# A change to a kernel

A Trainium2 kernel in Tile. Each change is traced through the code before it is run; then its result is given, and at the end why.

## The inputs

From the reference program:

~~~python
D_MODEL = 1024
BATCH = 1
SEQ = 2048
DEPTH = 1
D_MIX = D_MODEL
MLA_HEADS = 8
MLA_NOPE = 64
MLA_ROPE = 32
MLA_V = 64
MLA_WIDTH = MLA_HEADS * MLA_V
Q_LORA = 256
KV_LORA = 128
ROPE_THETA = 10000.0
Q_BLOCK = 128
CHUNK = 128
G_HEADS = 8
G_WIDTH = D_MIX - MLA_WIDTH
G_HEAD_DIM = G_WIDTH // G_HEADS
D_IN = Q_LORA + KV_LORA + MLA_ROPE + MLA_WIDTH + 3 * G_WIDTH
DN_ALPHA = (2.0 * DEPTH) ** 0.25
DN_BETA = (8.0 * DEPTH) ** -0.25
EPS = 1e-5
kernel_name = "hybrid_mla_gmlp_parallel_deepnorm"
_first_inputs = setup_inputs
_narrow_inputs = setup_inputs
~~~

The reference program's inputs, by name, type and shape:

~~~text
x: float32 [1, 2048, 1024]
positions: int32 [1, 2048]
w_in: float32 [1024, 2464]
q_norm_g: float32 [256]
w_uq: float32 [256, 768]
kv_norm_g: float32 [128]
w_ukv: float32 [128, 1024]
sgu_norm_g: float32 [512]
sgu_norm_b: float32 [512]
w_spatial: float32 [8, 128, 128]
b_spatial: float32 [8, 128]
w_out: float32 [1024, 1024]
ln_g: float32 [1024]
ln_b: float32 [1024]
~~~

## The kernel

This version passes the check below.

~~~python
import math
from contextlib import ExitStack
import concourse.bass as bass
import concourse.tile as tile
from concourse import bass_utils, mybir
from concourse.masks import make_identity
from concourse._compat import with_exitstack
F32 = mybir.dt.float32
F32R = mybir.dt.float32r
BF16 = mybir.dt.bfloat16
I32 = mybir.dt.int32
AF = mybir.ActivationFunctionType
ALU = mybir.AluOpType
AX = mybir.AxisListType
P = 128
S = 2048
D = 1024
KT = D // P
H = 8
NOPE, ROPE, DV = 64, 32, 64
DQK = NOPE + ROPE
QL, KVL = 256, 128
GW = 512
NB = S // P
NT = S // 512
EPS = 1e-5
ALPHA = 2.0 ** 0.25
SCALE = 1.0 / math.sqrt(DQK)
NEG = -1e30
RND = 12582912.0
INV_FREQ = [1.0, 0.5623413324356079, 0.3162277638912201, 0.17782793939113617,
            0.10000000149011612, 0.05623412877321243, 0.03162277862429619,
            0.017782794311642647, 0.009999999776482582, 0.005623413249850273,
            0.003162277862429619, 0.0017782794311642647, 0.0010000000474974513,
            0.000562341301701963, 0.0003162277862429619, 0.00017782794020604342]
def _inv_two_pi_parts(n):
    from fractions import Fraction
    rest = Fraction(15915494309189533576888376337251436203445964574046, 10 ** 50)
    parts = []
    for _ in range(n):
        e = math.floor(math.log2(float(rest)))
        q = Fraction(2) ** (e - 10)
        k = int(rest / q)
        parts.append(float(k * q))
        rest -= k * q
    return parts
@with_exitstack
def hybrid_layer_kernel(ctx: ExitStack, tc: tile.TileContext, xT, x, pos, w_feat, w_v, w_c,
                        w_uq, w_uk, w_uv, g_c, sgu_g, sgu_b, w_spT, b_sp,
                        w_out, ln_g, ln_b, out):
    nc = tc.nc
    act, dve, pool, pe, sp = nc.scalar, nc.vector, nc.gpsimd, nc.tensor, nc.sync
    PSUM = bass.MemoryType.PSUM
    def block_order(qt):
        diag, n, order = [4 * qt, 4 * qt + 1, 4 * qt + 2], 4 * qt // 3, []
        for i in range(3):
            order += range(i * n, (i + 1) * n if i < 2 else 4 * qt)
            order.append(diag[i])
        return order
    SLAG, VLAG, CLAG = 2, 3, 2
    SKEW, DEFER = 4, 6
    YSTART, VLATE, VSTEP = 6, 12, 2
    sb = ctx.enter_context(tc.tile_pool(name="sb", bufs=1))
    dram = ctx.enter_context(tc.tile_pool(name="dram", bufs=1, space=bass.MemoryType.DRAM))
    ps_a = ctx.enter_context(tc.tile_pool(name="ps_a", bufs=4, space=PSUM))
    ps_b = ctx.enter_context(tc.tile_pool(name="ps_b", bufs=2, space=PSUM))
    ps_c = ctx.enter_context(tc.tile_pool(name="ps_c", bufs=2, space=PSUM))
    za_d = dram.tile([4, P, S], F32, name="za_d")
    ob_d = dram.tile([4, P, S], F32, name="ob_d")
    oa_d = dram.tile([4, P, S], F32, name="oa_d")
    qn_d = dram.tile([2, 4, P, S], F32, name="qn_d")
    qr_d = dram.tile([2, 2, P, S], F32, name="qr_d")
    kr_d = dram.tile([2, ROPE, S], F32, name="kr_d")
    l_d = dram.tile([H, NT, 512], F32, name="l_d")
    r_d = dram.tile([H, NT, 512], F32, name="r_d")
    h_d = dram.tile([4, P, D], F32, name="h_d")
    def f(ap):
        return ap.bitcast(F32)
    def sub(eng, out_, a, b):
        eng.tensor_tensor(out=out_, in0=a, in1=b, op=ALU.subtract)
    def bank_a():
        return ps_a.tile([P, 512], F32, name="bank_a")
    def bank_b():
        return ps_b.tile([P, 512], F32, name="bank_b")
    def bank_c():
        return ps_c.tile([P, 512], F32, name="bank_c")
    def newton(y, v, t):
        dve.tensor_tensor(out=t, in0=y, in1=y, op=ALU.mult)
        dve.scalar_tensor_tensor(out=t, in0=t, scalar=-0.5, in1=v, op0=ALU.mult, op1=ALU.mult)
        dve.scalar_tensor_tensor(out=y, in0=t, scalar=1.5, in1=y, op0=ALU.add, op1=ALU.mult)
    def rsqrt(y, v, t):
        yi, ti = y.bitcast(I32), t.bitcast(I32)
        dve.tensor_scalar(out=ti, in0=v.bitcast(I32), scalar1=1, scalar2=None,
                          op0=ALU.logical_shift_right)
        dve.tensor_scalar(out=yi, in0=ti, scalar1=-1.0, scalar2=float(0x5F3759DF),
                          op0=ALU.mult, op1=ALU.add)
        for _ in range(3):
            newton(y, v, t)
    ident = sb.tile([P, P], F32, name="ident")
    ident16 = sb.tile([P, P], BF16, name="ident16")
    mask16 = sb.tile([P, 3, P], BF16, name="mask16")
    zo = sb.tile([P, 192], F32R, name="zo")
    ckv = sb.tile([P, 2, S], F32R, name="ckv")
    cos_t = sb.tile([P, NB, 16], F32, name="cos_t")
    sin_t = sb.tile([P, NB, 16], F32, name="sin_t")
    ring = sb.tile([P, 6 * 2048], F32R, name="ring")
    xbuf = sb.tile([P, 4 * 4096], F32R, name="xbuf")
    def area16(shape, dt, name):
        return sb.tile(shape, dt, name=name, tag="area16")
    def area12(shape, name):
        return sb.tile(shape, F32R, name=name, tag="area12")
    def raw2k(shape):
        return sb.tile(shape, F32, name="raw", tag="raw", bufs=5)
    def consts_early():
        make_identity(nc, ident)
        make_identity(nc, ident16)
        pool.memset(mask16, 0.0)
        pool.memset(mask16[:, 0, :], NEG)
        pool.affine_select(out=mask16[:, 1, :], in_=mask16[:, 1, :], pattern=[[1, P]],
                           compare_op=ALU.is_ge, fill=NEG, base=0, channel_multiplier=-1)
        pool.affine_select(out=mask16[:, 2, :], in_=mask16[:, 2, :], pattern=[[-1, P]],
                           compare_op=ALU.is_ge, fill=NEG, base=0, channel_multiplier=1)
        pool.memset(f(zo[:, 0:64]), 0.0)
        pool.memset(f(zo[:, 64:128]), 1.0)
        pool.memset(f(zo[:, 128:192]), 0.0)
    pools = {}
    att = {"ph": [xbuf[:, 10240 + i * 512:10752 + i * 512] for i in range(4)]}
    def t2_tile(shape, dt, name, bufs):
        return pools["t2"].tile(shape, dt, name=name, tag=name, bufs=bufs)
    def load_kv_w():
        wkv = att["wkv"] = area12([P, 2, 2, 512], "wkv")
        for i, src in enumerate((w_uk, w_uv)):
            raw = raw2k([P, 512])
            sp.dma_start(out=raw, in_=src)
            act.copy(out=wkv[:, i, 0], in_=raw)
            sub(dve, wkv[:, i, 1], raw, f(wkv[:, i, 0]))
    kt = [ring[0:DQK + 1, i * 4096:(i + 1) * 4096].rearrange("p (c s) -> p c s", c=2) for i in range(3)]
    q1 = xbuf[0:DQK + 1, 12288:16384].rearrange("p (c s) -> p c s", c=2)
    zo_ = [zo[:, 0:128], zo[:, 64:192]]
    def qs_(h):
        return q1 if h % 2 else att["q0"][0:DQK + 1]
    def q_alloc():
        att["q0"] = area16([P, 2, S], F32R, "q0")
    vt = xbuf[:, 0:NB * 640].rearrange("p (g b n) -> p b g n", b=NB, g=2)
    vt5 = xbuf[:, 0:NB * 640].rearrange("p (g b c d) -> p b g c d", b=NB, g=2, d=64)
    def kslot(h):
        return kt[h % 3]
    def k_init(i):
        for c in range(2):
            sp.dma_start(out=f(kt[i][NOPE:DQK, c, :]), in_=kr_d[c])
        pool.memset(f(kt[i][DQK:DQK + 1, 0, :]), 1.0)
    def v_init(b):
        pool.memset(f(vt[:, b, :, 128:192]), 1.0)
    def k_unit(pr_, st):
        ss = slice(st * 512, (st + 1) * 512)
        cs = slice(pr_ * P, (pr_ + 1) * P)
        xps = bank_c()
        for i, (w, c) in enumerate(((0, 0), (1, 0), (0, 1))):
            pe.matmul(xps, att["wkv"][:, 0, w, cs], ckv[:, c, ss], start=(i == 0), stop=(i == 2))
        for e in range(2):
            k_ = kslot(2 * pr_ + e)
            rows = slice(64 * e, 64 * e + 64)
            act.copy(out=k_[0:64, 0, ss], in_=xps[rows])
            sub(dve, k_[0:64, 1, ss], xps[rows], f(k_[0:64, 0, ss]))
    def v_unit(g, b):
        bs = slice(b * P, (b + 1) * P)
        cs = slice(g * 256, (g + 1) * 256)
        xps = bank_c()
        for i, (c, w) in enumerate(((0, 0), (0, 1), (1, 0))):
            pe.matmul(xps[:, :256], ckv[:, c, bs], att["wkv"][:, 1, w, cs], start=(i == 0), stop=(i == 2))
        src = xps[:, 0:256].rearrange("p (g e d) -> p g e d", g=2, d=64)
        hi = vt[:, b, :, 64:320].rearrange("p g (e d) -> p g e d", e=2)[:, :, :, 0:64]
        lo = vt5[:, b, :, 0:5:4, :]
        act.copy(out=hi, in_=src)
        sub(dve, lo, src, f(hi))
    def q_load(h, cols=slice(0, S)):
        qn, qr = 64 * (h % 2), 32 * (h % 4)
        for rows, src in ((slice(0, NOPE), qn_d[:, h // 2, qn:qn + 64]), (slice(NOPE, DQK), qr_d[:, h // 4, qr:qr + 32])):
            sp.dma_start(out=f(qs_(h)[rows, :, cols]), in_=src.rearrange("c p s -> p c s")[:, :, cols])
    mx = {}
    def max_chunks(qb):
        end = (qb + 1) * P
        bounds = list(range(0, end, 512))
        if len(bounds) > 1 and end - bounds[-1] < 256:
            bounds[-1] -= 128
        return [(lo, bounds[c + 1] if c + 1 < len(bounds) else max(end, 256)) for c, lo in enumerate(bounds)]
    def max_unit(h, qb, c):
        if h not in mx:
            mx[h] = sb.tile([P, NB, 4], F32, name="mxt", tag="mxt", bufs=2)
            pool.memset(mx[h], NEG)
        q_, k_ = qs_(h), kslot(h)
        end = (qb + 1) * P
        ch = max_chunks(qb)
        lo, hi = ch[c]
        last = c + 1 == len(ch)
        xps = bank_c()
        pe.matmul(xps[:, :hi - lo], q_[0:DQK, 0, qb * P:end], k_[0:DQK, 0, lo:hi], start=True, stop=not last)
        if last:
            m0 = end - P - lo
            pe.matmul(xps[:, m0:m0 + P], ident16, mask16[:, 2, :], start=False, stop=True)
        dve.tensor_reduce(out=mx[h][:, qb, c:c + 1], in_=xps[:, :min(hi, end) - lo], axis=AX.X, op=ALU.max)
    def m_finish(h, qt=None):
        n = NB if qt is None else 4
        b0 = 0 if qt is None else 4 * qt
        mm_ = sb.tile([P, NB], F32, name="mrow", tag="mrow", bufs=2)
        dve.tensor_reduce(out=mm_[:, 0:n], in_=mx[h][:, b0:b0 + n], axis=AX.X, op=ALU.max)
        xps = bank_c()
        pe.transpose(xps[0:n, 0:P], mm_[:, 0:n], ident)
        ms = sb.tile([NB, P], F32R, name="mst", tag="mst", bufs=2)
        act.mul(out=ms[0:n], in_=xps[0:n, 0:P], mul=-1.0)
        sp.dma_start(out=f(qs_(h)[DQK:DQK + 1, 0, b0 * P:(b0 + n) * P]), in_=f(ms[0:n]))
    def max_units(h, qt):
        u = [(lambda qb=qb, c=c: max_unit(h, qb, c)) for qb in range(4 * qt, 4 * qt + 4)
             for c in range(len(max_chunks(qb)))]
        return u + [lambda: m_finish(h, qt)]
    def prep(h):
        u = [lambda: q_load(h)]
        if h % 2 == 0:
            u += [(lambda st=st: k_unit(h // 2, st)) for st in range(NT)]
        for qt in range(NT):
            u += max_units(h, qt)
        return u
    def v_units(g):
        return [(lambda b=b: v_unit(g, b)) for b in range(NB)]
    pair = {}
    def finish(h, qt, a_ps, b_ps):
        pr_, e = divmod(h, 2)
        own, oth = slice(64 * e, 64 * e + 64), slice(64 - 64 * e, 128 - 64 * e)
        ts = slice(qt * 512, (qt + 1) * 512)
        if e == 0:
            pair[qt] = t2_tile([P, 512], F32, "opair", 4)
        o_ = pair[qt]
        bsb = t2_tile([P, 512], F32, "bsb", 2)
        act.copy(out=o_[own], in_=a_ps[oth])
        act.copy(out=bsb, in_=b_ps)
        sp.dma_start(out=l_d[h, qt:qt + 1, :], in_=bsb[64 - 64 * e:65 - 64 * e, :])
        dve.tensor_tensor(out=o_[own], in0=a_ps[own], in1=o_[own], op=ALU.add)
        pool.tensor_tensor(out=o_[own], in0=o_[own], in1=bsb[own], op=ALU.add)
        return lambda acc: finish2(h, qt, o_, acc)
    def finish2(h, qt, o_, acc):
        pr_, e = divmod(h, 2)
        ts = slice(qt * 512, (qt + 1) * 512)
        lc = sb.tile([P, 2, 4], F32, name="lc", tag="lc", bufs=3)
        sp.dma_start(out=lc[:, 0], in_=l_d[h, qt].rearrange("(p c) -> p c", c=4))
        if acc is not None:
            aps = bank_c()
            ac = acc.rearrange("p (q c) -> p c q", c=4)
            for c in range(4):
                pe.matmul(aps[:, c:c + 1], ac[:, c], f(zo[:, 64:65]), start=True, stop=True)
            dve.tensor_tensor(out=lc[:, 0], in0=lc[:, 0], in1=aps[:, 0:4], op=ALU.add)
        dve.reciprocal(lc[:, 1], lc[:, 0])
        sp.dma_start(out=r_d[h, qt].rearrange("(p c) -> p c", c=4), in_=lc[:, 1])
        if e == 1:
            zt = raw2k([P, 512])
            sp.dma_start(out=zt, in_=za_d[pr_, :, ts])
            rb = t2_tile([P, 512], F32, "rb", 2)
            for i in range(2):
                sp.dma_start(out=rb[64 * i:64 * i + 64], in_=r_d[h - 1 + i, qt:qt + 1, :].broadcast_to([64, 512]))
            pool.tensor_tensor(out=o_, in0=o_, in1=rb, op=ALU.mult)
            pool.tensor_tensor(out=o_, in0=o_, in1=zt, op=ALU.mult)
            sp.dma_start(out=oa_d[pr_, :, ts], in_=o_)
    deferred = []
    def tick():
        for d in deferred:
            d[0] -= 1
        while deferred and deferred[0][0] <= 0:
            deferred.pop(0)[1]()
    def main_units(h):
        q_, k_ = qs_(h), kslot(h)
        e, g = h % 2, (h % 4) // 2
        units = []
        for qt in range(NT):
            st_ = {}
            def scores(j, o_, c0, w, qt=qt):
                qs = slice(qt * 512 + c0, qt * 512 + c0 + w)
                js = slice(j * P, (j + 1) * P)
                d = j - 4 * qt
                pe.matmul(o_, k_[0:DQK + 1, 0, js], q_[0:DQK + 1, 0, qs], start=True, stop=False)
                pe.matmul(o_, k_[0:DQK, 1, js], q_[0:DQK, 0, qs], start=False, stop=False)
                pe.matmul(o_, k_[0:DQK, 0, js], q_[0:DQK, 1, qs], start=False, stop=(d < 0))
                if d >= 0:
                    m = mask16[:, 1, :] if d < 3 else mask16[:, 0:2, :]
                    pe.matmul(o_[:, 0:P if d < 3 else 2 * P], ident16, m, start=False, stop=True)
            def score(j, qt=qt, st_=st_, scores=scores):
                d = j - 4 * qt
                c0 = P if d == 1 else 0
                sps = bank_a()
                o_ = sps[:, c0:512]
                if d < 2:
                    scores(j, o_, c0, 512 - c0)
                else:
                    scores(j, sps[:, 0:256], 256, 256)
                    scores(j + 1, sps[:, 256:512], 256, 256)
                n_ = att["n"] = att.get("n", -1) + 1
                if n_ < 2:
                    att["ph"].append(t2_tile([P, 512], F32R, f"ph{n_}", 1))
                ph = att["ph"][n_ % 6]
                pl = t2_tile([P, 512], F32R, "pl", 5)
                act.activation(out=o_, in_=o_, func=AF.Exp, scale=SCALE)
                act.copy(out=ph[:, c0:512], in_=o_)
                sub(dve, pl[:, c0:512], o_, f(ph[:, c0:512]))
                st_[j] = (ph, pl)
                if qt > 0:
                    if d < 2:
                        parts = [(slice(c0, 512), ph[:, c0:512])]
                    else:
                        parts = [(slice(256, 512), ph[:, i * 256:i * 256 + 256]) for i in range(2)]
                    for cs, p_ in parts:
                        if 'p0' not in st_:
                            st_['p0'] = ph
                        elif 'acc' not in st_:
                            st_['acc'] = t2_tile([P, 512], F32, "acc", 2)
                            pool.tensor_tensor(out=st_['acc'], in0=f(st_['p0']), in1=f(p_), op=ALU.add)
                        else:
                            pool.tensor_tensor(out=st_['acc'][:, cs], in0=st_['acc'][:, cs], in1=f(p_), op=ALU.add)
            def pv(j, qt=qt, st_=st_):
                d = j - 4 * qt
                if 'a' not in st_:
                    st_['a'], st_['b'] = bank_b(), bank_b()
                    st_['left'] = 4 * qt + 4
                a_ps, b_ps = st_['a'], st_['b']
                ph, pl = st_.pop(j)
                if d < 2:
                    c0 = P if d == 1 else 0
                    parts = [(j, slice(c0, 512), slice(c0, 512))]
                else:
                    parts = [(j + i, slice(256, 512), slice(256 * i, 256 * i + 256)) for i in range(2)]
                for jj, cs, ps in parts:
                    v_ = vt[:, jj, g]
                    first, last = st_['left'] == 4 * qt + 4, st_['left'] == 1
                    st_['left'] -= 1
                    va, vb = (v_[:, 0:128], v_[:, 64:192]) if e == 0 else (v_[:, 192:320], v_[:, 128:256])
                    pe.matmul(a_ps[:, cs], va, ph[:, ps], start=first, stop=last)
                    pe.matmul(b_ps[:, cs], vb, pl[:, ps], start=first, stop=last and qt > 0)
                    if qt == 0:
                        pe.matmul(b_ps[:, cs], zo_[e], ph[:, ps], start=False, stop=last)
                if last:
                    rest = finish(h, qt, a_ps, b_ps)
                    deferred.append([DEFER, lambda: rest(st_.get('acc'))])
            units += [(score, j, pv) for j in block_order(qt)]
        seq = []
        for i in range(len(units) + SKEW):
            def u(i=i):
                tick()
                if i < len(units):
                    units[i][0](units[i][1])
                if i >= SKEW:
                    units[i - SKEW][2](units[i - SKEW][1])
            seq.append(u)
        return seq
    with ExitStack() as ph1:
        c1 = ph1.enter_context(tc.tile_pool(name="c1", bufs=1))
        tp = ph1.enter_context(tc.tile_pool(name="tp", bufs=1))
        wr = ring.rearrange("p (s c k n) -> p s c k n", s=6, c=2, k=KT)
        wr_h, wr_l = wr[:, :, 0], wr[:, :, 1]
        xv = xbuf.rearrange("p (t c k n) -> p t c k n", t=2, c=2, k=KT)
        def tmp(shape, dt=F32, name="tmp"):
            return tp.tile(shape, dt, name=name, tag="tmp2k", bufs=12)
        def small(shape, name, bufs=3):
            return tp.tile(shape, F32, name=name, tag=name, bufs=bufs)
        def load_w(slot, src):
            for q in range(2):
                ks = slice(4 * q, 4 * q + 4)
                raw = raw2k([P, 4, P])
                sp.dma_start(out=raw, in_=src[:, ks, :])
                act.copy(out=wr_h[:, slot, ks, :], in_=raw)
                sub(pool, wr_l[:, slot, ks, :], raw, f(wr_h[:, slot, ks, :]))
        def load_wide(k, src, n, eng):
            raw = raw2k([P, 4, n])
            sp.dma_start(out=raw, in_=src[:, k, :].rearrange("p (s n) -> p s n", n=n))
            act.copy(out=wr_h[:, 0:4, k, :n], in_=raw)
            sub(eng, wr_l[:, 0:4, k, :n], raw, f(wr_h[:, 0:4, k, :n]))
        def load_x(st, k):
            t = st % 2
            raw = raw2k([P, 512])
            sp.dma_start(out=raw, in_=xT[k * P:(k + 1) * P, st * 512:(st + 1) * 512])
            act.copy(out=xv[:, t, 0, k], in_=raw)
            sub(dve, xv[:, t, 1, k], raw, f(xv[:, t, 0, k]))
        gc_bc = c1.tile([P, QL + KVL], F32, name="gc_bc")
        sg_bc = c1.tile([P, GW], F32, name="sg_bc")
        sb_bc = c1.tile([P, GW], F32, name="sb_bc")
        bsp_bc = c1.tile([P, 4, P], F32, name="bsp_bc")
        def bcast(dst, src, n):
            sp.dma_start(out=dst, in_=src.rearrange("(o n) -> o n", o=1).broadcast_to([n, src.shape[0]]))
        def load_consts():
            bcast(sg_bc, sgu_g, P)
            bcast(sb_bc, sgu_b, P)
            for e in range(2):
                sp.dma_start(out=bsp_bc[64 * e:64 * e + 64], in_=b_sp[e:e + 1].broadcast_to([64, 4, P]))
            bcast(gc_bc, g_c, P)
        def load_spatial():
            wsp = area12([P, 2, H, P], "wsp")
            for hh in range(2):
                hs = slice(4 * hh, 4 * hh + 4)
                raw = raw2k([P, 4, P])
                sp.dma_start(out=raw, in_=w_spT[:, hs, :])
                for j in range(4):
                    pool.affine_select(out=raw[:, j, :], in_=raw[:, j, :], pattern=[[1, P]],
                                       compare_op=ALU.is_ge, fill=0.0, base=0, channel_multiplier=-1)
                act.copy(out=wsp[:, 0, hs, :], in_=raw)
                sub(pool, wsp[:, 1, hs, :], raw, f(wsp[:, 0, hs, :]))
            return wsp
        def load_uq():
            uq = area12([P, 2, 2, 768], "uq")
            for k in range(2):
                for c0, n in ((0, 512), (512, 256)):
                    raw = raw2k([P, n])
                    sp.dma_start(out=raw, in_=w_uq[:, k, c0:c0 + n])
                    act.copy(out=uq[:, 0, k, c0:c0 + n], in_=raw)
                    sub(dve, uq[:, 1, k, c0:c0 + n], raw, f(uq[:, 0, k, c0:c0 + n]))
            return uq
        def rope_units():
            pr = tmp([NB, P, 2], name="pr").bitcast(I32)
            sp.dma_start(out=pr, in_=pos.bitcast(I32).rearrange("(b p two) -> b p two", p=P, two=2))
            pf = tmp([NB, P], name="pf")
            dve.tensor_copy(pf, pr[:, :, 0])
            pps = bank_c()
            pe.transpose(pps[:, 0:NB], pf, ident[0:NB, 0:NB])
            blk = [tmp([P, 2, NB, 16], name=f"rope{i}") for i in range(3)]
            ang, a_l = blk[0][:, 0], blk[0][:, 1]
            acc, t = blk[1][:, 0], blk[1][:, 1]
            r, pc = blk[2][:, 0], blk[2][:, 1, 0]
            dve.tensor_copy(pc, pps[:, 0:NB])
            for i in range(16):
                dve.tensor_scalar(out=ang[:, :, i], in0=pc, scalar1=INV_FREQ[i], scalar2=None, op0=ALU.mult)
            a_hr = tmp([P, NB, 16], F32R, name="rope_h")
            dve.tensor_copy(a_hr, ang)
            a_h = f(a_hr)
            sub(dve, a_l, ang, a_h)
            dve.memset(acc, 0.0)
            def near(dst, src, unit):
                dve.tensor_scalar(out=r, in0=src, scalar1=1.0 / unit, scalar2=RND, op0=ALU.mult, op1=ALU.add)
                dve.tensor_scalar(out=r, in0=r, scalar1=RND, scalar2=unit, op0=ALU.subtract, op1=ALU.mult)
                sub(dve, dst, src, r)
            def term(a, part, top):
                dve.tensor_scalar(out=t, in0=a, scalar1=part, scalar2=None, op0=ALU.mult)
                if top > 20:
                    near(t, t, 2048.0)
                if top > -2:
                    near(t, t, 1.0)
                dve.tensor_tensor(out=acc, in0=acc, in1=t, op=ALU.add)
            def last():
                near(t, acc, 1.0)
                dve.tensor_scalar(out=acc, in0=t, scalar1=0.25, scalar2=None, op0=ALU.add)
                near(acc, acc, 1.0)
                act.activation(out=sin_t, in_=t, func=AF.Sin, scale=2.0 * math.pi)
                act.activation(out=cos_t, in_=acc, func=AF.Sin, scale=2.0 * math.pi)
            units = []
            for a, lim in ((a_h, 28), (a_l, 16)):
                for i, part in enumerate(_inv_two_pi_parts(5)):
                    if lim - 11 * i >= -36:
                        units.append(lambda a=a, part=part, top=lim - 11 * i: term(a, part, top))
            units.append(last)
            return units
        def tok_mm(dst, st, j, n, cols, ks=range(KT)):
            js = slice(j * P, (j + 1) * P)
            xh, xl = xv[:, st % 2, 0], xv[:, st % 2, 1]
            for k in ks:
                for i, (a, b) in enumerate(((xh, wr_h), (xh, wr_l), (xl, wr_h))):
                    pe.matmul(dst[:, :n], a[:, k, js], b[:, 0:4, k, 0:cols],
                              start=(k == 0 and i == 0), stop=(k == KT - 1 and i == 2))
        def feat_mm(dst, st, slot):
            xh, xl = xv[:, st % 2, 0], xv[:, st % 2, 1]
            for k in range(KT):
                for i, (a, b) in enumerate(((wr_h, xh), (wr_l, xh), (wr_h, xl))):
                    pe.matmul(dst, a[:, slot, k, :], b[:, k, :],
                              start=(k == 0 and i == 0), stop=(k == KT - 1 and i == 2))
        def sgu_act(mm):
            gv = tmp([P, 512], name="gv")
            act.activation(out=gv, in_=mm, func=AF.Gelu)
            return gv
        def sgu_norm(gv):
            st6 = small([P, 6], "st6")
            dve.bn_stats(out=st6, in_=gv)
            mv = small([P, 2], "mv")
            dve.bn_aggr(out=mv, in_=st6)
            sm = small([P, 3], "sm")
            dve.tensor_scalar(out=sm[:, 0:1], in0=mv[:, 1:2], scalar1=EPS, scalar2=None, op0=ALU.add)
            rsqrt(sm[:, 1:2], sm[:, 0:1], sm[:, 2:3])
            dve.scalar_tensor_tensor(out=gv, in0=gv, scalar=mv[:, 0:1], in1=sg_bc, op0=ALU.subtract, op1=ALU.mult)
            dve.scalar_tensor_tensor(out=gv, in0=gv, scalar=sm[:, 1:2], in1=sb_bc, op0=ALU.mult, op1=ALU.add)
            return gv
        def sgu_split(gv):
            vh = tmp([P, 512], F32R, name="vh")
            vl = tmp([P, 512], F32R, name="vl")
            act.copy(out=vh, in_=gv)
            sub(dve, vl, gv, f(vh))
            return vh, vl
        def sgu_mix(vh, vl, wsp, gate, ts):
            for half in range(2):
                sg = bank_b().rearrange("p (a b) -> p a b", a=2)
                for a2 in range(2):
                    pr_ = 2 * half + a2
                    cs = slice(pr_ * P, (pr_ + 1) * P)
                    hs = slice(2 * pr_, 2 * pr_ + 2)
                    for i, (a, b) in enumerate(((vh, 0), (vh, 1), (vl, 0))):
                        pe.matmul(sg[:, a2, :], a[:, cs], wsp[:, b, hs, :], start=(i == 0), stop=(i == 2))
                for e in range(2):
                    rows = slice(64 * e, 64 * e + 64)
                    dve.tensor_tensor(out=gate[rows, 2 * half:2 * half + 2, ts], in0=sg[rows, :, e * P:(e + 1) * P],
                                      in1=bsp_bc[rows, 2 * half:2 * half + 2], op=ALU.add)
        def c_norm(mm, b):
            st6 = small([P, 2, 6], "cst6")
            mv = small([P, 2, 2], "cmv")
            sm = small([P, 3, 2], "csm")
            cn = tmp([P, 416], name="cn")
            act.copy(out=cn, in_=mm[:, 0:416])
            for i, cs in enumerate((slice(0, 256), slice(256, 384))):
                dve.bn_stats(out=st6[:, i, :], in_=cn[:, cs])
            for i in range(2):
                dve.bn_aggr(out=mv[:, i, :], in_=st6[:, i, :])
            dve.tensor_tensor(out=sm[:, 0, :], in0=mv[:, :, 0], in1=mv[:, :, 0], op=ALU.mult)
            dve.scalar_tensor_tensor(out=sm[:, 0, :], in0=sm[:, 0, :], scalar=EPS, in1=mv[:, :, 1],
                                     op0=ALU.add, op1=ALU.add)
            rsqrt(sm[:, 1, :], sm[:, 0, :], sm[:, 2, :])
            for i, cs in enumerate((slice(0, 256), slice(256, 384))):
                dve.scalar_tensor_tensor(out=cn[:, cs], in0=cn[:, cs], scalar=sm[:, 1, i:i + 1], in1=gc_bc[:, cs],
                                         op0=ALU.mult, op1=ALU.mult)
            rt = small([P, 4, 16], "rt")
            t1, t2 = cn[:, 384:400], cn[:, 400:416]
            co, si = cos_t[:, b, :], sin_t[:, b, :]
            for i, (a, c) in enumerate(((t1, co), (t2, si), (t1, si), (t2, co))):
                dve.tensor_tensor(out=rt[:, i, :], in0=a, in1=c, op=ALU.mult)
            sub(dve, cn[:, 384:400], rt[:, 0, :], rt[:, 1, :])
            dve.tensor_tensor(out=cn[:, 400:416], in0=rt[:, 2, :], in1=rt[:, 3, :], op=ALU.add)
            return cn
        def c_turn(cn, b, cq):
            tt = bank_c().rearrange("p (a b) -> p a b", a=4)
            for i in range(3):
                pe.transpose(tt[:, i, :], cn[:, i * P:(i + 1) * P], ident)
            pe.transpose(tt[0:32, 3, :], cn[:, 384:416], ident)
            js = slice((b % 4) * P, (b % 4 + 1) * P)
            bs = slice(b * P, (b + 1) * P)
            act.copy(out=cq[:, 0, :, js], in_=tt[:, 0:2, :])
            sub(dve, cq[:, 1, :, js], tt[:, 0:2, :], f(cq[:, 0, :, js]))
            act.copy(out=ckv[:, 0, bs], in_=tt[:, 2, :])
            sub(dve, ckv[:, 1, bs], tt[:, 2, :], f(ckv[:, 0, bs]))
            krs = tp.tile([32, 2, P], F32R, name="krs", tag="krs", bufs=2)
            act.copy(out=krs[:, 0, :], in_=tt[0:32, 3, :])
            sub(dve, krs[:, 1, :], tt[0:32, 3, :], f(krs[:, 0, :]))
            sp.dma_start(out=kr_d[:, :, bs].rearrange("t r s -> r t s"), in_=f(krs))
        def q_out(src_ps, dst):
            qh = tmp([P, 512], F32R, name="qh")
            ql = tmp([P, 512], F32R, name="ql")
            act.copy(out=qh, in_=src_ps)
            sub(dve, ql, src_ps, f(qh))
            for i, qq in enumerate((qh, ql)):
                sp.dma_start(out=dst[i], in_=f(qq))
        def q_rope_mm(cq, uq, b):
            js = slice((b % 4) * P, (b % 4 + 1) * P)
            mm = bank_a()
            for k in range(2):
                for i, (a, w) in enumerate(((0, 0), (0, 1), (1, 0))):
                    pe.matmul(mm[:, :256], cq[:, a, k, js], uq[:, w, k, 512:768],
                              start=(k == 0 and i == 0), stop=(k == 1 and i == 2))
            qv = mm[:, 0:256].rearrange("p (h r) -> p h r", r=32)
            rt = tmp([P, 4, 8, 16], name="qrt")
            qr = tmp([P, 8, 32], name="qr")
            co = cos_t[:, b:b + 1, :].broadcast_to([P, 8, 16])
            si = sin_t[:, b:b + 1, :].broadcast_to([P, 8, 16])
            t1, t2 = qv[:, :, 0:16], qv[:, :, 16:32]
            for i, (a, c) in enumerate(((t1, co), (t2, si), (t1, si), (t2, co))):
                dve.tensor_tensor(out=rt[:, i], in0=a, in1=c, op=ALU.mult)
            sub(pool, qr[:, :, 0:16], rt[:, 0], rt[:, 1])
            pool.tensor_tensor(out=qr[:, :, 16:32], in0=rt[:, 2], in1=rt[:, 3], op=ALU.add)
            return qr.rearrange("p h r -> p (h r)")
        def q_nope(cq, uq, pr_, ss):
            mm = bank_a()
            cs = slice(pr_ * P, (pr_ + 1) * P)
            for k in range(2):
                for i, (w, a) in enumerate(((0, 0), (1, 0), (0, 1))):
                    pe.matmul(mm, uq[:, w, k, cs], cq[:, a, k, :],
                              start=(k == 0 and i == 0), stop=(k == 1 and i == 2))
            q_out(mm, qn_d[:, pr_, :, ss])
        def q_units(st, cq, uq):
            ss = slice(st * 512, (st + 1) * 512)
            qr = {}
            units = []
            def rope_mm(j):
                qr[j] = q_rope_mm(cq, uq, 4 * st + j)
            def rope_turn(g):
                tt = bank_c()
                for j in range(4):
                    pe.transpose(tt[:, j * P:(j + 1) * P], qr[j][:, g * P:(g + 1) * P], ident)
                q_out(tt, qr_d[:, g, :, ss])
            for j in range(4):
                units.append(lambda j=j: rope_mm(j))
                units.append(lambda j=j: q_nope(cq, uq, j, ss))
            for g in range(2):
                units.append(lambda g=g: rope_turn(g))
            return units
        def feat_act(c, mm):
            tt = tmp([P, 512], name="act_t")
            act.activation(out=tt, in_=mm, func=AF.Gelu if 4 <= c < 8 else AF.Silu)
            return tt
        def feat_out(c, st, tt, gate):
            ss = slice(st * 512, (st + 1) * 512)
            if c < 8:
                gg = gate[:, c % 4, (st % 2) * 512:(st % 2 + 1) * 512]
                if c < 4:
                    pool.tensor_tensor(out=gg, in0=gg, in1=tt, op=ALU.mult)
                else:
                    pool.tensor_tensor(out=tt, in0=gg, in1=tt, op=ALU.mult)
                    sp.dma_start(out=ob_d[c % 4, :, ss], in_=tt)
            else:
                sp.dma_start(out=za_d[c - 8, :, ss], in_=tt)
        def feat(c, st, slot, gate=None):
            mm = bank_a()
            feat_mm(mm, st, slot)
            feat_out(c, st, feat_act(c, mm), gate)
        ring_a = [4, 5, 0, 1, 2, 3, 4, 5]
        for hf in range(2):
            if hf == 0:
                warm = small([P, 1], "warm", 1)
                pool.memset(warm, 0.0)
                act.activation(out=warm, in_=warm, func=AF.Gelu)
                for k in range(KT):
                    load_x(0, k)
                    load_wide(k, w_v, P, dve if k < 4 else pool)
                consts_early()
                load_consts()
            wsp = load_spatial()
            gate = area16([P, 4, 1024], F32, "gate")
            if hf == 0:
                for k in range(KT):
                    load_x(1, k)
            if hf == 0:
                first = [bank_a() for _ in range(4)]
                for k in range(KT):
                    for j in range(4):
                        tok_mm(first[j], 0, j, 512, P, ks=[k])
                first = [sgu_act(mm) for mm in first]
            gvs, vs, late = {}, {}, []
            def v_step(t):
                if t < 8:
                    if hf == 0 and t < 4:
                        pass
                    else:
                        mm = bank_a()
                        tok_mm(mm, 2 * hf + t // 4, t % 4, 512, P)
                    gvs[t] = sgu_norm(sgu_act(mm) if hf or t > 3 else first[t])
                if 0 <= t - SLAG < 8:
                    vs[t - SLAG] = sgu_split(gvs.pop(t - SLAG))
                if 0 <= t - VLAG < 8:
                    sgu_mix(*vs.pop(t - VLAG), wsp, gate, slice((t - VLAG) * P, (t - VLAG + 1) * P))
            for t in range(8):
                v_step(t)
            load_w(ring_a[0], w_feat[0])
            rope = []
            for c in range(8):
                if c < 7:
                    load_w(ring_a[c + 1], w_feat[c + 1])
                for s2 in range(2):
                    st = 2 * hf + s2
                    mm = bank_a()
                    feat_mm(mm, st, ring_a[c])
                    tt = feat_act(c, mm)
                    late.append((c, st, tt))
                    if 2 * c + s2 < VLAG:
                        v_step(8 + 2 * c + s2)
                    if 2 * c + s2 >= VLAG - 1 or s2 == 0:
                        while late:
                            feat_out(*late.pop(0), gate)
                if hf == 0 and c == 2:
                    rope = rope_units()
                for _ in range(2):
                    if rope:
                        rope.pop(0)()
            while rope:
                rope.pop(0)()
            for k in range(KT):
                load_wide(k, w_c, 104, pool)
            uq = load_uq()
            cq = area16([P, 2, 2, 2, 512], F32R, "cq")
            for c in (8, 9):
                load_w(4 + c % 2, w_feat[c])
            cns = {}
            fill = []
            def c_step(t):
                if t < 8:
                    mm = bank_a()
                    tok_mm(mm, 2 * hf + t // 4, t % 4, 416, 104)
                    cns[t] = c_norm(mm, 8 * hf + t)
                if 0 <= t - CLAG < 8:
                    c_turn(cns.pop(t - CLAG), 8 * hf + t - CLAG, cq[:, (t - CLAG) // 4])
                if t == 3 + CLAG:
                    fill.extend(q_units(2 * hf, cq[:, 0], uq))
                if t == 7 + CLAG:
                    fill.extend(q_units(2 * hf + 1, cq[:, 1], uq))
            def run(n):
                for _ in range(n):
                    if fill:
                        fill.pop(0)()
            for t in range(8):
                c_step(t)
                run(4)
            za = [(8, 0), (8, 1), (9, 0), (9, 1), (10, 0), (11, 0), (10, 1), (11, 1)]
            for i, (c, s2) in enumerate(za):
                feat(c, 2 * hf + s2, 4 + c % 2)
                if i < CLAG:
                    c_step(8 + i)
                if i in (1, 3):
                    load_w(4 + (i // 2) % 2, w_feat[10 + i // 2])
                run(10)
                if hf == 0 and i in (5, 7):
                    for k in range(KT):
                        load_x(2 + i // 6, k)
                        if i == 5:
                            load_wide(k, w_v, P, pool)
                if hf == 1:
                    if i == CLAG - 1:
                        fill.extend([load_kv_w, q_alloc, lambda: k_init(0), lambda: k_init(1)])
                        fill.extend([(lambda st=st: q_load(0, slice(st * 512, (st + 1) * 512))) for st in range(NT)])
                        fill.extend([(lambda st=st: k_unit(0, st)) for st in range(NT)])
                        for qt in range(4):
                            fill.extend(max_units(0, qt))
                    if i == 5:
                        for b in range(9):
                            v_init(b)
                            fill.insert(4 * b, lambda b=b: v_unit(0, b))
                    if i == 7:
                        run(100)
                        k_init(2)
                        for b in range(9, VLATE):
                            v_init(b)
                            v_unit(0, b)
    def out_alloc():
        att["oa12"] = area12([P, 6, 512], "oa12")
    def wo16_alloc():
        att["wo16"] = area16([P, 2, 2, D], F32R, "wo16")
    def wo(k, c):
        if k in (2, 3):
            return att["wo16"][:, k - 2, c]
        if k in (6, 7):
            return ckv[:, k - 6, c * 1024:(c + 1) * 1024]
        i = {4: 4, 5: 5, 0: 0, 1: 1}[k]
        return ring[:, i * 2048 + c * 1024:i * 2048 + (c + 1) * 1024]
    def load_wo(k):
        for n in range(2):
            ns = slice(n * 512, (n + 1) * 512)
            raw = raw2k([P, 512])
            sp.dma_start(out=raw, in_=w_out[k * P:(k + 1) * P, ns])
            act.copy(out=wo(k, 0)[:, ns], in_=raw)
            sub(dve, wo(k, 1)[:, ns], raw, f(wo(k, 0)[:, ns]))
    def mo(st, k, c):
        i = 2 * k + c
        if st % 2:
            return ring[:, 4096 + i * 512:4608 + i * 512] if i < 8 else xbuf[:, 8192 + i * 512:8704 + i * 512]
        return xbuf[:, i * 512:i * 512 + 512] if i < 10 else att["oa12"][:, i - 10]
    def load_m(st, k):
        raw = raw2k([P, 512])
        src = oa_d if k < 4 else ob_d
        sp.dma_start(out=raw, in_=src[k % 4, :, st * 512:(st + 1) * 512])
        act.copy(out=mo(st, k, 0), in_=raw)
        sub(dve, mo(st, k, 1), raw, f(mo(st, k, 0)))
    KORD = [4, 5, 6, 7, 0, 1, 2, 3]
    ST6 = sb.tile([P, 4, 2, 6], F32, name="ST6")
    def y_mm(y, st, j, ns, ks):
        js = slice(j * P, (j + 1) * P)
        for k in ks:
            for i, (a, w) in enumerate(((0, 0), (0, 1), (1, 0))):
                pe.matmul(y, mo(st, k, a)[:, js], wo(k, w)[:, ns],
                          start=(k == KORD[0] and i == 0), stop=(k == KORD[-1] and i == 2))
    def y_early_units(j, n):
        ns = slice(n * 512, (n + 1) * 512)
        st_ = {}
        def part(i):
            if i == 0:
                st_["y"] = bank_c()
                st_["x"] = raw2k([P, 512])
                sp.dma_start(out=st_["x"], in_=x[j * P:(j + 1) * P, ns])
            y_mm(st_["y"], 0, j, ns, KORD[2 * i:2 * i + 2])
            if i == 3:
                xr = st_["x"]
                dve.scalar_tensor_tensor(out=xr, in0=xr, scalar=ALPHA, in1=st_["y"], op0=ALU.mult, op1=ALU.add)
                dve.bn_stats(out=ST6[:, j, n, :], in_=xr)
                sp.dma_start(out=h_d[j, :, ns], in_=xr)
        return [(lambda i=i: part(i)) for i in range(4)]
    with ExitStack() as ph2:
        pools["t2"] = ph2.enter_context(tc.tile_pool(name="t2", bufs=1))
        for h in range(H):
            mu = main_units(h)
            pre = prep(h + 1) if h + 1 < H else []
            first = 0
            if h == 0:
                for i, b in enumerate(range(VLATE, NB)):
                    pre.insert(VSTEP * i, lambda b=b: (v_init(b), v_unit(0, b)))
            if h == 7:
                pre = [out_alloc, wo16_alloc]
                for k in KORD:
                    pre += [lambda k=k: load_wo(k), lambda k=k: load_m(0, k)]
                for j in range(4):
                    for n in range(2):
                        pre += y_early_units(j, n)
                first = YSTART
            done = 0
            for i, u in enumerate(mu):
                u()
                want = max(0, i + 1 - first) * len(pre) // (len(mu) - first)
                while done < want:
                    pre[done]()
                    done += 1
                if h == H - 1 and i >= len(mu) - SKEW:
                    n_ = i - (len(mu) - SKEW)
                    for k in KORD[n_ * 8 // SKEW:(n_ + 1) * 8 // SKEW]:
                        load_m(1, k)
            if h == H - 1:
                while deferred:
                    tick()
            if h == 3:
                for u in v_units(1):
                    u()
        def half(tag, bufs=1):
            return t2_tile([P, 512], F32, tag, bufs)
        lg_bc = [half("opair", 4) for _ in range(2)]
        lb_bc = [half("rb", 2), half("opair", 4)]
        for dst, src in ((lg_bc, ln_g), (lb_bc, ln_b)):
            for n in range(2):
                sp.dma_start(out=dst[n], in_=src[n * 512:(n + 1) * 512].rearrange("(o n) -> o n", o=1).broadcast_to([P, 512]))
        def x_load(b):
            xr = [half("ph0"), half("ph1")] if b % 2 else [half("acc", 2) for _ in range(2)]
            for n in range(2):
                sp.dma_start(out=xr[n], in_=x[b * P:(b + 1) * P, n * 512:(n + 1) * 512])
            return xr
        def stat(shape, name):
            return sb.tile(shape, F32, name=name, tag=name, bufs=2)
        def norm(b, hh, st6):
            mv, sm = stat([P, 2], "mv"), stat([P, 3], "sm")
            dve.bn_aggr(out=mv, in_=st6.rearrange("p a b -> p (a b)"))
            dve.tensor_scalar(out=sm[:, 0:1], in0=mv[:, 1:2], scalar1=EPS, scalar2=None, op0=ALU.add)
            act.activation(out=sm[:, 1:2], in_=sm[:, 0:1], func=AF.Sqrt)
            dve.reciprocal(sm[:, 1:2], sm[:, 1:2])
            newton(sm[:, 1:2], sm[:, 0:1], sm[:, 2:3])
            for n in range(2):
                dve.scalar_tensor_tensor(out=hh[n], in0=hh[n], scalar=mv[:, 0:1], in1=lg_bc[n],
                                         op0=ALU.subtract, op1=ALU.mult)
                dve.scalar_tensor_tensor(out=hh[n], in0=hh[n], scalar=sm[:, 1:2], in1=lb_bc[n],
                                         op0=ALU.mult, op1=ALU.add)
                sp.dma_start(out=out[b * P:(b + 1) * P, n * 512:(n + 1) * 512], in_=hh[n])
        for st in range(1, NT):
            if st + 1 < NT:
                for k in KORD:
                    load_m(st + 1, k)
            for j in range(4):
                b = st * 4 + j
                xr = x_load(b)
                hh = [half("pl", 5) for _ in range(2)]
                cuts = ((0, 0, 512), (1, 0, 512)) if b < NB - 1 else ((0, 0, 512), (1, 0, 256), (1, 256, 512))
                st6 = stat([P, len(cuts), 6], f"yst{len(cuts)}")
                for i, (n, c0, c1) in enumerate(cuts):
                    y = bank_a()[:, 0:c1 - c0]
                    y_mm(y, st, j, slice(n * 512 + c0, n * 512 + c1), KORD)
                    h_ = hh[n][:, c0:c1]
                    dve.scalar_tensor_tensor(out=h_, in0=xr[n][:, c0:c1], scalar=ALPHA, in1=y,
                                             op0=ALU.mult, op1=ALU.add)
                    dve.bn_stats(out=st6[:, i, :], in_=h_)
                norm(b, hh, st6)
                if j % 2 and st < 3:
                    b_ = 2 * (st - 1) + j // 2
                    hh = [half("pl", 5) for _ in range(2)]
                    for n in range(2):
                        sp.dma_start(out=hh[n], in_=h_d[b_, :, n * 512:(n + 1) * 512])
                    norm(b_, hh, ST6[:, b_])
_OUTS = [((S, D), 'float32')]
def _arrange(inputs):
    import numpy as np
    a = {k: np.asarray(v) for k, v in inputs.items()}
    x = a["x"][0]
    w_in = a["w_in"]
    wt = w_in.reshape(KT, P, -1).transpose(1, 0, 2)
    o = np.cumsum([0, QL, KVL, ROPE, 512, 512, 512, 512])
    za, u, v, zb = (wt[:, :, o[i]:o[i + 1]] for i in (3, 4, 5, 6))
    def chunks(w, n):
        return w.reshape(P, KT, -1, n).transpose(2, 0, 1, 3)
    w_feat = np.concatenate([chunks(zb, P), chunks(u, P), chunks(za, P)], 0)
    uq = a["w_uq"].reshape(2, P, H, DQK).transpose(1, 0, 2, 3)
    ukv = a["w_ukv"].reshape(P, H, NOPE + DV)
    return {
        "xT": x.T,
        "x": x,
        "pos": a["positions"][0],
        "w_feat": w_feat,
        "w_v": v,
        "w_c": wt[:, :, 0:416],
        "w_uq": np.concatenate([uq[:, :, :, :NOPE].reshape(P, 2, H * NOPE),
                                uq[:, :, :, NOPE:].reshape(P, 2, H * ROPE)], 2),
        "w_uk": ukv[:, :, :NOPE].reshape(P, H * NOPE),
        "w_uv": ukv[:, :, NOPE:].reshape(P, H * DV),
        "g_c": np.concatenate([a["q_norm_g"], a["kv_norm_g"]]),
        "sgu_g": a["sgu_norm_g"],
        "sgu_b": a["sgu_norm_b"],
        "w_spT": a["w_spatial"].transpose(2, 0, 1),
        "b_sp": a["b_spatial"].reshape(4, 2, P).transpose(1, 0, 2),
        "w_out": a["w_out"],
        "ln_g": a["ln_g"],
        "ln_b": a["ln_b"],
    }
def kernel(**inputs):
    import numpy as _np
    import concourse.bacc as _bacc
    import concourse.tile as _tile
    from concourse import mybir as _mybir
    from concourse.bass_utils import run_bass_kernel_spmd as _run
    nc = _bacc.Bacc("TRN2", target_bir_lowering=False, num_devices=1)
    arrays, args = {}, []
    for name, a in _arrange(inputs).items():
        a = _np.ascontiguousarray(a)
        if a.dtype.kind in "iu":
            a = a.astype(_np.int64)
        arrays[f"in_{name}_dram"] = a
        args.append(nc.dram_tensor(f"in_{name}_dram", a.shape, _mybir.dt.from_np(a.dtype), kind="ExternalInput").ap())
    for i, (shape, dtype) in enumerate(_OUTS):
        dt = _mybir.dt.from_np(_np.dtype(dtype))
        args.append(nc.dram_tensor(f"out_{i}_dram", shape, dt, kind="ExternalOutput").ap())
    with _tile.TileContext(nc) as tc:
        hybrid_layer_kernel(tc, *args)
    r = _run(nc, [arrays], core_ids=[0])
    got = tuple(r.results[0][f"out_{i}_dram"] for i in range(len(_OUTS)))
    return got[0].reshape(1, S, D)
~~~

## The check

Each version is built for the chip and then run in the instruction-level simulator with its race detector on. The run must end, and the outputs must be finite and agree with the reference within bounds. A version can fail by a data race, a semaphore race, a deadlock, NaN or inf, wrong values, a read of memory that it has not written, or a refusal by the build. The simulator fills memory that was never written with NaN and refuses most reads of bytes that still belong to an earlier tile. Tile gives a tile its slot at its first write; tiles of one tag take their slots in the order in which the code first writes them, while other ready work may be reordered; a deadlock over slots is found when the kernel is built.

## Change 1, to the kernel above

~~~diff
--- before.py
+++ after.py
@@ -57,7 +57,7 @@
             order += range(i * n, (i + 1) * n if i < 2 else 4 * qt)
             order.append(diag[i])
         return order
-    SLAG, VLAG, CLAG = 2, 3, 2
+    SLAG, VLAG, CLAG = 3, 5, 2
     SKEW, DEFER = 4, 6
     YSTART, VLATE, VSTEP = 6, 12, 2
     sb = ctx.enter_context(tc.tile_pool(name="sb", bufs=1))
@@ -370,12 +370,12 @@
             sp.dma_start(out=raw, in_=src[:, k, :].rearrange("p (s n) -> p s n", n=n))
             act.copy(out=wr_h[:, 0:4, k, :n], in_=raw)
             sub(eng, wr_l[:, 0:4, k, :n], raw, f(wr_h[:, 0:4, k, :n]))
-        def load_x(st, k):
+        def load_x(st, k, eng=dve):
             t = st % 2
             raw = raw2k([P, 512])
             sp.dma_start(out=raw, in_=xT[k * P:(k + 1) * P, st * 512:(st + 1) * 512])
             act.copy(out=xv[:, t, 0, k], in_=raw)
-            sub(dve, xv[:, t, 1, k], raw, f(xv[:, t, 0, k]))
+            sub(eng, xv[:, t, 1, k], raw, f(xv[:, t, 0, k]))
         gc_bc = c1.tile([P, QL + KVL], F32, name="gc_bc")
         sg_bc = c1.tile([P, GW], F32, name="sg_bc")
         sb_bc = c1.tile([P, GW], F32, name="sb_bc")
@@ -583,9 +583,11 @@
                 for j in range(4):
                     pe.transpose(tt[:, j * P:(j + 1) * P], qr[j][:, g * P:(g + 1) * P], ident)
                 q_out(tt, qr_d[:, g, :, ss])
-            for j in range(4):
-                units.append(lambda j=j: rope_mm(j))
-                units.append(lambda j=j: q_nope(cq, uq, j, ss))
+            for i in range(5):
+                if i < 4:
+                    units.append(lambda j=i: rope_mm(j))
+                if i > 0:
+                    units.append(lambda j=i - 1: q_nope(cq, uq, j, ss))
             for g in range(2):
                 units.append(lambda g=g: rope_turn(g))
             return units
@@ -618,18 +620,17 @@
                     load_x(0, k)
                     load_wide(k, w_v, P, dve if k < 4 else pool)
                 consts_early()
-                load_consts()
-            wsp = load_spatial()
-            gate = area16([P, 4, 1024], F32, "gate")
-            if hf == 0:
-                for k in range(KT):
-                    load_x(1, k)
-            if hf == 0:
                 first = [bank_a() for _ in range(4)]
                 for k in range(KT):
                     for j in range(4):
                         tok_mm(first[j], 0, j, 512, P, ks=[k])
-                first = [sgu_act(mm) for mm in first]
+                for k in range(KT):
+                    if k == 4:
+                        load_consts()
+                        first = [sgu_act(mm) for mm in first]
+                    load_x(1, k)
+            wsp = load_spatial()
+            gate = area16([P, 4, 1024], F32, "gate")
             gvs, vs, late = {}, {}, []
             def v_step(t):
                 if t < 8:
@@ -645,6 +646,9 @@
                     sgu_mix(*vs.pop(t - VLAG), wsp, gate, slice((t - VLAG) * P, (t - VLAG + 1) * P))
             for t in range(8):
                 v_step(t)
+                if hf == 1 and t < 4:
+                    load_x(3, 2 * t, pool)
+                    load_x(3, 2 * t + 1, pool)
             load_w(ring_a[0], w_feat[0])
             rope = []
             for c in range(8):
@@ -702,11 +706,10 @@
                 if i in (1, 3):
                     load_w(4 + (i // 2) % 2, w_feat[10 + i // 2])
                 run(10)
-                if hf == 0 and i in (5, 7):
+                if hf == 0 and i == 5:
                     for k in range(KT):
-                        load_x(2 + i // 6, k)
-                        if i == 5:
-                            load_wide(k, w_v, P, pool)
+                        load_x(2, k)
+                        load_wide(k, w_v, P, pool)
                 if hf == 1:
                     if i == CLAG - 1:
                         fill.extend([load_kv_w, q_alloc, lambda: k_init(0), lambda: k_init(1)])
~~~

### Trace

1. The diff, in order.
 - `SLAG, VLAG, CLAG = 2, 3, 2` becomes `3, 5, 2`: split and mix lag the norm more. This touches tag `tmp2k` (12 slots), `gvs`, `vs`, `gate`, and the `late` drain condition.
 - `load_x` gains `eng=dve`. The subtraction into `xv[:, t, 1, k]` can go to the pool engine.
 - `q_units` now emits rope_mm(0), rope_mm(1), nope(0), ..., nope(3). This touches `bank_a` (4 banks) and `tmp2k`.
 - In hf 0, the `first` matmuls move ahead of `load_consts`, `load_spatial`, `gate` and `load_x(1, k)`. The Gelu reads come at k == 4. This touches `raw` (5 slots), `bank_a` and `area12`.
 - In hf 1, `load_x(3, ...)` runs after v_step 0 to 3, two at a time, on the pool engine.
 - At the end of hf 0, i == 7 no longer loads x; i == 5 still loads x part 2 and w_v.

2. `load_x` with `pool`. Operands are `raw` (SBUF F32), `f(xv[..0, k])` (SBUF) and the output `xv[..1, k]` (SBUF). The Trainium skill's GPSIMD Engine Reference bars that engine from PSUM, and no operand is in PSUM. Legal.

3. Who writes x part 3 before its first read? `t = st % 2` gives slot 1. In hf 1, v_step(0..3) runs `tok_mm(mm, 2 * hf + t // 4, ...)` with st = 2, slot 0, loaded at i == 5 of hf 0. After t = 0, 1, 2, 3 the loads cover k = 0..1, 2..3, 4..5, 6..7. v_step(4) is the first with st = 3 and follows all eight. The old readers of slot 1 (st = 1) end with `feat(11, 1, ...)` at i == 7 of hf 0, emitted earlier, so the write-after-read is tracked. This closes.

4. Loading x part 2 at i == 5 overwrites slot 0 while za entries i = 6, 7 remain. Those are (10, 1) and (11, 1), so st = 1, slot 1. The last st = 0 entry is (11, 0) at i = 5, whose `feat` comes before the loads. `load_wide(k, w_v, ...)` writes ring slots 0..3; the remaining feats use slots 4 and 5. Closed.

5. The moved `first` block. Four `bank_a` tiles are written, with k from 0 to 7 for each j. They read `xv` slot 0 and ring 0..3, which were loaded just before. The Gelu reads at k == 4 release the four banks before v_step(4) asks for a fifth. `load_x(1, 0..3)` emitted in between needs only `raw` slots, each freed by its own copy and subtraction. `load_consts` precedes the first reads of `sg_bc` in v_step(0) and `bsp_bc` in `sgu_mix`. `wsp` still comes before any mix. No slot cycle.

6. `q_units`. rope_mm(j) is emitted no later than before, and q_nope(j) one unit later. For `bank_a`, each unit takes one bank, whose readers are emitted in the same unit. For `tmp2k`, four `qr` tiles live until the turns, up to three `cn`, one `qrt`, and `qh`/`ql`: 4 + 3 + 1 + 2 = 10, within 12. `rope_turn(0)` comes after all four `qr[j]`. Fine.

7. Does `tmp2k` overflow with the larger lags, giving a build deadlock? At v_step(t), middle trip t = 6: live `gv` are 3, 4, 5, 6 (4 tiles). Split of 3 adds vh/vl beside pairs 1 and 2, so 6 tiles. Total 10. Mix(1) then frees two. In hf 0 the four early `gv` at t = 3 plus one pair make 6. In the feature loop at index 0: `tt` is 1, `gv` 5, 6, 7 are 3, pairs 3, 4 and new 5 are 6, total 10. Index 1: 1 + 2 + 6 = 9, `tt` 0 having been drained. Index 2: held `tt` 1, new `tt` 1, `gv` 7, pairs 5, 6, 7: 2 + 1 + 6 = 9. No deadlock from this tag.

8. Do all mixes still happen? `if 2 * c + s2 < VLAG` runs v_step(8..12) at indices 0..4. Mix index is t − 5, so 3, 4, 5, 6, 7. The eight v_steps before the loop mix 0, 1, 2. All eight are mixed, the last at index 4 (c = 2, s2 = 0).

9. Does every `feat_out` come after the mixes whose columns it reads? It uses `gg = gate[:, c % 4, (st % 2) * 512:...]`, so s2 = 0 needs mixes 0..3 and s2 = 1 needs mixes 4..7. The drain runs `if 2 * c + s2 >= VLAG - 1 or s2 == 0`, and `while late` pops everything, whatever its s2.
 - Index 0: v_step(8) mixes 3, and the drain pops (0, st 0), needing 0..3. Satisfied.
 - Index 1: v_step(9) mixes 4. 1 >= 4 is false and s2 = 1, so (0, st 1) is held.
 - Index 2 (c = 1, s2 = 0): v_step(10) mixes 5. s2 == 0 is true, so (0, st 1) and (1, st 0) are both popped. (0, st 1) reads `gate[:, 0, 512:1024]`, while only 512:768 is written. Mixes 6 and 7 (columns 768:1024) come at indices 3 and 4.
 With the old VLAG = 3, index 2 ran mix 7 just before that drain, so the same condition held there.

10. What lies in those 256 columns? In hf 0 `gate` is the first tile written under `area16`; `cq` and `q0` come later. Columns 768:1024 of block 0 have no earlier writer. The instruction `pool.tensor_tensor(out=gg, in0=gg, in1=tt, op=ALU.mult)` reads them unwritten. Dependency tracking follows program order, so it cannot move this read after later mixes; it makes the later mixes wait instead. Mixes 6 and 7 then overwrite the product with `sg + bsp`, so the silu factor would also be lost for block 0. The same pattern recurs at index 4: the held (1, st 1) drains after mix 7, which is correct, so only c = 0 is hit.

11. Weighing. The operand, `raw`, PSUM, x-slot and `tmp2k` suspicions all closed. The early drain is fixed by program order and met on every schedule, in the first half. Its first effect is a read of unwritten `gate` bytes; the NaN product and the unmultiplied values only follow from it. The forecast is a failure by a read of memory never written.

Verdict before the run: it reads memory that it has not written, or goes out of bounds (chance of passing: 3 in 100).

### Result

The version read memory that it had not written, or went out of bounds.

~~~text
RuntimeError: Attempt to read data for sbuf tensor gate_345 (id: 51) accessed memory that's partially uninitialized
~~~

## Trying a fix

Steps 9 and 10 found it: `gate_345` is the first half's `gate`, and the partially uninitialized read is `in0=gg` at index 2. The repair must hold second-half entries until mix 7 at index `VLAG - 1`; the drain test alone decides that.

~~~diff
--- before.py
+++ after.py
@@ -663,5 +663,5 @@
                     if 2 * c + s2 < VLAG:
                         v_step(8 + 2 * c + s2)
-                    if 2 * c + s2 >= VLAG - 1 or s2 == 0:
+                    if 2 * c + s2 >= VLAG - 1 or 2 * c + s2 == 0:
                         while late:
                             feat_out(*late.pop(0), gate)
~~~

Index 0 drains its entry after mixes 0 to 3, and everything from indices 1 to 4 drains at index 4 after mix 7, so every column read is written. Live `tmp2k` tiles number 9 at index 2, 7 at index 3 and 6 at index 4, under the 12 slots, and `rope_units` starts only after index 5. The remaining risk is a fault in the moved loads or the reordered units that the early stop hid. Chance of passing: 90 in 100.

The patched version passed the check.

The run confirms that the early drain was the fault and that no second fault which the check can see hid behind it; the patched version was not run on a chip. The patch cures it and keeps the longer lags and the reordered loads and units. It gives up one early drain: (1, st 0) needs only mixes 0 to 3 and could leave at index 2, yet waits until index 4. A test of `st % 2` per entry would spare that wait.

## Why change 1 failed

The deciding rule is in the code: an entry with odd `st` reads the second half of `gate`, so it may go out only after mix 7. Before the change, the clause `s2 == 0` was safe because `VLAG` 3 put that mix at index 2, ahead of the drain.

A chip would be harmed, by the code's order: mixes 6 and 7 come later and overwrite their columns of block 0, so the Silu factor is lost there whatever the bytes held before. Not run.

The trace in hindsight. The forecast was right. Step 9 decided it: its trip table recounts correctly, with mixes 3, 4, 5 at indices 0, 1, 2 and mixes 6, 7 at indices 3, 4. Step 10 adds that no earlier tile wrote those columns.

Step 6 is false in "q_nope(j) one unit later". Counting units from 0, the old places are 1, 3, 5, 7 and the new ones 2, 4, 6, 7, so `q_nope` for j = 3 keeps its place. The slot count of 10 stands.

The patched version changes only the drain and passes, which settles the doubt there. It also bears out that the moved loads, the reordered units and the `tmp2k` slots pass the check together.

To carry over. When a change lengthens a lag such as `VLAG`, list for each trip the blocks already written beside every entry that a shared drain pops, held entries of the other half included, because a clause like `s2 == 0` may have been safe only at the old lag.
